# A change to a kernel

A Trainium2 kernel in Tile. Each change is traced through the code before it is run; then its result is given, and at the end why.

## The inputs

From the reference program:

~~~python
D_MODEL = 1024
BATCH = 1
SEQ = 512
DEPTH = 2
N_MIXERS = 2
N_POOL_LAYERS = (DEPTH + 1) // 2
N_ATTN_LAYERS = DEPTH // 2
ALPHA = (2.0 * DEPTH) ** 0.25
BETA = (8.0 * DEPTH) ** -0.25
LN_EPS = 1e-5
POOL_WINDOWS = (2, 4, 8, 16)
N_GROUPS = len(POOL_WINDOWS)
GROUP_W = D_MODEL // N_GROUPS
HEAD_DIM = 64
N_HEADS = D_MODEL // (2 * HEAD_DIM)
V_DIM = 2 * HEAD_DIM
D_ATTN = N_HEADS * V_DIM
Q_BLOCK = 128
NUM_BUCKETS = 32
MAX_EXACT = NUM_BUCKETS // 2
MAX_DISTANCE = 128
D_FF = ((int(math.ceil(8 * D_MODEL / 3)) + 255) // 256) * 256
kernel_name = "hybrid_pool_diffattn_deepnorm"
_drawn_inputs = setup_inputs
def setup_inputs(seed: int = 0) -> dict:
    key = jax.random.key(seed)
    ks = jax.random.split(key, 20)
    f32 = jnp.float32
    nrm = lambda k, s: jax.random.normal(k, s, f32)
    x = nrm(ks[0], (BATCH, SEQ, D_MODEL))
    pool_w = nrm(ks[1], (N_POOL_LAYERS, N_GROUPS, GROUP_W, GROUP_W)) * (GROUP_W ** -0.5) * BETA
    pool_scale = 1.0 + 0.02 * nrm(ks[2], (N_POOL_LAYERS, D_MODEL))
    w_qk = nrm(ks[3], (N_ATTN_LAYERS, D_MODEL, 2 * D_ATTN)) * (D_MODEL ** -0.5)
    w_v = nrm(ks[4], (N_ATTN_LAYERS, D_MODEL, D_ATTN)) * (D_MODEL ** -0.5) * BETA
    w_qkv = jnp.concatenate([w_qk, w_v], axis=-1)
    w_o = nrm(ks[5], (N_ATTN_LAYERS, D_ATTN, D_MODEL)) * (D_ATTN ** -0.5) * BETA
    lam_p = 0.1 * nrm(ks[6], (N_ATTN_LAYERS, 4, HEAD_DIM))
    subln_g = 1.0 + 0.02 * nrm(ks[7], (N_ATTN_LAYERS, V_DIM))
    rel_table = 0.5 * nrm(ks[8], (NUM_BUCKETS, N_HEADS))
    w_gate = nrm(ks[9], (DEPTH, D_MODEL, D_FF)) * (D_MODEL ** -0.5) * BETA
    w_up = nrm(ks[10], (DEPTH, D_MODEL, D_FF)) * (D_MODEL ** -0.5) * BETA
    w_down = nrm(ks[11], (DEPTH, D_FF, D_MODEL)) * (D_FF ** -0.5) * BETA
    ln_mix_g = 1.0 + 0.02 * nrm(ks[12], (DEPTH, D_MODEL))
    ln_mix_b = 0.02 * nrm(ks[13], (DEPTH, D_MODEL))
    ln_ffn_g = 1.0 + 0.02 * nrm(ks[14], (DEPTH, D_MODEL))
    ln_ffn_b = 0.02 * nrm(ks[15], (DEPTH, D_MODEL))
    return {"x": x, "pool_w": pool_w, "pool_scale": pool_scale, "w_qkv": w_qkv, "w_o": w_o,
            "lam_p": lam_p, "subln_g": subln_g, "rel_table": rel_table, "w_gate": w_gate,
            "w_up": w_up, "w_down": w_down, "ln_mix_g": ln_mix_g, "ln_mix_b": ln_mix_b,
            "ln_ffn_g": ln_ffn_g, "ln_ffn_b": ln_ffn_b}
def setup_inputs(seed=0):
    import zlib
    import numpy as np
    out = dict(_drawn_inputs(seed))
    spreads = {}
    factors = {'pool_scale': 8.0, 'subln_g': 8.0}
    for name, (base, spread) in spreads.items():
        noise = np.random.default_rng([zlib.crc32(name.encode()), seed]).standard_normal(out[name].shape)
        drawn = base * np.exp(spread * noise) if base else spread * noise
        out[name] = __import__('jax').numpy.asarray(drawn.astype(out[name].dtype))
    for name, factor in factors.items():
        out[name] = (out[name] * factor).astype(out[name].dtype)
    return out
~~~

## The kernel

This version passes the check below. Parts that the changes do not touch are left out, as marked.

~~~python
import math
from contextlib import ExitStack
import ml_dtypes
import numpy as np
import concourse.bass as bass
import concourse.tile as tile
from concourse import mybir
from concourse._compat import with_exitstack
from concourse.masks import make_identity
F32 = mybir.dt.float32
F32R = mybir.dt.float32r
BF16 = mybir.dt.bfloat16
AF = mybir.ActivationFunctionType
ALU = mybir.AluOpType
P = 128
S = 512
D = 1024
FF = 2816
DEPTH = 2
KB = D // P
SB = S // P
FB = FF // P
HEADS = 8
HD = 64
WINDOWS = (2, 4, 8, 16)
GW = D // 4
ALPHA = (2.0 * DEPTH) ** 0.25
EPS = 1e-5
LAMBDA_INIT = 0.8 - 0.6 * math.exp(-0.3 * 1)
NUM_BUCKETS = 32
MAX_EXACT = 16
MAX_DISTANCE = 128
MASKED = -1.0e30
LINE = 640
NEAR = 512
BAND = 144
OFF = [0, 128, 384, 768]
AOFF = [896, 256, 640, 0]
AW = 1408
NSC = 1280
WBUFS = 6
RAWS = 5
HALF = FB // 2
DOWN = ("P1", "Q5", "P6", "Q3", "P7", "P2", "Q4")
SPLIT = (3, 4, 5, 6, 7, 8, 9, 10)
EARLY = (1, 0)
PRE = SPLIT[:2]
SUMS = 3
SPARED = {2: 6, 3: 7, 4: 9}
ORDER = "f0 f1 f2 f3 f4 f5 p3 p4 p5 p6 p7 p8 p9 p10".split()
def units(layer):
    todo = [(u[0], int(u[1:])) for u in ORDER]
    return [u for u in todo if u[0] == "p" or u[1] >= EARLY[layer]]
def lookahead(k, p):
    return 4 if k in PRE or p in ("P1", "Q5", "P6") and k < 6 else 5
GATE = ("P1", "Q5", "P6", "Q3", "P7", "P2", "Q4")
BEGUN = ("P6", "Q5", "P7", "Q3", "Q4")
PAIRS = [(0, 2), (2, 2), (4, 2), (6, 2), (8, 2), (10, 1)]
@with_exitstack
def trunk(ctx, tc, x, wall, pscale, lam_p, subln, table, lng, lnb, band, first, onehot, out):
    nc = tc.nc
    keep = ctx.enter_context(tc.tile_pool(name="keep", bufs=1))
    ps = ctx.enter_context(tc.tile_pool(name="ps", bufs=8, space=bass.MemoryType.PSUM))
    dram = ctx.enter_context(tc.tile_pool(name="dram", bufs=1, space=bass.MemoryType.DRAM))
    def bank(name):
        return ps.tile([P, 512], F32, tag="bank", name=name)
    xt = keep.tile([P, 2, 2, KB, 256], F32R, name="xt")
    def region(name):
        return keep.tile([P, 8192], F32R, tag="region", name=name)
    pooled = region("pooled").rearrange("p (i k t) -> p i k t", i=2, k=KB)
    ph, pl = pooled[:, 0], pooled[:, 1]
    def weight_pair(name):
        return tuple(
            keep.tile([P, 1024], F32R, tag=f"w{q}", name=f"{name}{q}", bufs=WBUFS) for q in "hl"
        )
    first_pair = weight_pair("pw0")
    res = keep.tile([P, SB, D], F32, name="res")
    def load_x(s):
        for d in range(2):
            c = slice(d * 512, (d + 1) * 512)
            nc.sync.dma_start(out=res[:, s, c], in_=x[s * P : (s + 1) * P, c])
    parts = {}
    raws = {}
# ... lines 84 to 88 left out
    def rows_of_ffn(layer, c):
        g = list(range(c, c + 2 * EARLY[layer]))
        g += [c + 4 * k + i for k in PRE for i in (0, 3)]
        for kind, i in units(layer):
            g += [c + 2 * i + j for j in range(2)] if kind == "f" else [c + 4 * i + j for j in range(4)]
        return g + list(range(c + 2 * FB, c + 3 * FB))
    order_of_rows = (
        [vrow[0], vrow[0] + 1, vrow[3], vrow[3] + 1, qrow, qrow + 1, vrow[0], vrow[0] + 1]
        + [qrow + 2, qrow + 3, vrow[2], vrow[2] + 1]
        + list(range(qrow + 4, qrow + 2 * HEADS))
    )
    rows_of_wall = [0, 1] + rows_of_ffn(0, 2)
    attn = len(rows_of_wall)
    rows_of_wall += order_of_rows + list(range(qrow + 2 * HEADS, qrow + 3 * HEADS))
    rows_of_wall += rows_of_ffn(1, qrow + 3 * HEADS)
    total = len(rows_of_wall)
    added = {attn + 6 + r: vrow[1] + r for r in range(2)}
    by_dma = {attn + c for c in (9, *range(12, 24))}
    def fetch(upto):
        while fetched[0] < min(upto, total):
            c = fetched[0]
            raws[c] = keep.tile([P, 1024], F32, tag="raw", name=f"raw{c}", bufs=RAWS)
            nc.sync.dma_start(out=raws[c], in_=wall[rows_of_wall[c]])
            if c in added:
                nc.gpsimd.dma_start(out=raws[c], in_=wall[added[c]], accum_op=ALU.add)
            fetched[0] += 1
    def split(dst_h, dst_l, src, scale=1.0, low=None):
        if scale != 1.0:
            nc.scalar.mul(dst_h, src, scale)
            nc.vector.scalar_tensor_tensor(
                dst_l, src, scale, dst_h.bitcast(F32), op0=ALU.mult, op1=ALU.subtract
            )
        else:
            nc.scalar.copy(dst_h, src)
            (low or nc.vector).tensor_tensor(dst_l, src, dst_h.bitcast(F32), op=ALU.subtract)
    def ready(upto, low=None):
        while divided[0] < min(upto, total):
            c = divided[0]
# ... lines 127 to 139 left out
    def weights(c):
        ready(c + 1)
        return parts[c]
    def mm3(acc, a, b, start, stop):
        (ah, al), (bh, bl) = a, b
        nc.tensor.matmul(acc, ah, bh, start=start, stop=False)
        nc.tensor.matmul(acc, ah, bl, start=False, stop=False)
        nc.tensor.matmul(acc, al, bh, start=False, stop=stop)
    ident = keep.tile([P, P], F32, name="ident")
    make_identity(nc, ident)
    mhalf = keep.tile([P, 1], F32, name="mhalf")
    nc.gpsimd.memset(mhalf, -0.5)
    eps_t = keep.tile([P, 1], F32, name="eps_t")
    nc.gpsimd.memset(eps_t, EPS)
    gT = keep.tile([P, 2 * DEPTH, KB], F32, name="gT")
    bT = keep.tile([P, 2 * DEPTH, KB], F32, name="bT")
    def x_at(k, lo, hi):
        if hi - lo > 256:
            return tuple(xt[:, :, i, k, :] for i in range(2))
        a = lo // 256
        return tuple(xt[:, a, i, k, lo - 256 * a : hi - 256 * a] for i in range(2))
    def wide(acc, lo, hi):
        return acc.rearrange("p (a b) -> p a b", a=2) if hi - lo > 256 else acc[:, lo:hi]
    gbs = {}
    def load_gb(n):
        gb = keep.tile([P, 2, D], F32, tag="gb", name=f"gb{n}")
        nc.sync.dma_start(out=gb[:, 0, :], in_=lng[n : n + 1, :].broadcast_to([P, D]))
        nc.sync.dma_start(out=gb[:, 1, :], in_=lnb[n : n + 1, :].broadcast_to([P, D]))
        gbs[n] = gb
    def residual(s, d, acc, scale=ALPHA):
        z = res[:, s, d * 512 : (d + 1) * 512]
        nc.vector.scalar_tensor_tensor(z, z, scale, acc, op0=ALU.mult, op1=ALU.add)
    stats = {}
    def stat(n, s, d):
        if (n, s) not in stats:
            stats[n, s] = keep.tile([P, 2, 6], F32, tag="st", name=f"st{n}_{s}", bufs=4)
        nc.vector.bn_stats(stats[n, s][:, d, :], res[:, s, d * 512 : (d + 1) * 512])
    scales = {}
    def spread_of(n, s):
        mv = keep.tile([P, 2], F32, tag="mv", name=f"mv{n}_{s}", bufs=2)
        nc.vector.bn_aggr(mv, stats.pop((n, s)))
        rs = keep.tile([P, 1], F32, tag="rs", name=f"rs{n}_{s}", bufs=2)
        nc.vector.tensor_scalar(rs, mv[:, 1:2], scalar1=EPS, scalar2=None, op0=ALU.add)
        nc.gpsimd.tensor_tensor(rs, rs, mhalf, op=ALU.pow)
        scales[n, s] = (mv, rs)
    def norm(n, s, done=None):
        if (n, s) not in scales:
            spread_of(n, s)
        mv, rs = scales.pop((n, s))
        z = res[:, s, :]
        if not done:
            nc.vector.tensor_scalar(
                z, z, scalar1=mv[:, 0:1], scalar2=rs, op0=ALU.subtract, op1=ALU.mult
            )
            return
        gb = gbs[n]
        halves = [slice(d * 512, (d + 1) * 512) for d in range(2)]
        for c in halves:
            nc.vector.scalar_tensor_tensor(
                z[:, c], z[:, c], mv[:, 0:1], gb[:, 0, c], op0=ALU.subtract, op1=ALU.mult
            )
        for c in halves:
            nc.vector.scalar_tensor_tensor(
                z[:, c], z[:, c], rs, gb[:, 1, c], op0=ALU.mult, op1=ALU.add
            )
            done(s, c)
    def affine(n, s):
        z = res[:, s, :]
        gb = gbs[n]
        nc.vector.tensor_tensor(z, z, gb[:, 0, :], op=ALU.mult)
        nc.vector.tensor_tensor(z, z, gb[:, 1, :], op=ALU.add)
    turns = {}
    def transposed(n, s):
        turns[n, s] = [bank(f"pt{n}_{s}_{i}") for i in range(2)]
        for kk in range(KB):
            nc.tensor.transpose(
                turns[n, s][kk // 4][:, kk % 4 * P : (kk % 4 + 1) * P],
                res[:, s, kk * P : (kk + 1) * P],
                ident,
            )
    def turned(n, s, kept=None):
        for i, pt in enumerate(turns.pop((n, s))):
            if kept:
                y = kept[i][:, :, s % 2 * P : (s % 2 + 1) * P]
            else:
                y = keep.tile([P, 4, P], F32, tag="y", name=f"y{n}_{s}_{i}", bufs=2)
# ... lines 226 to 236 left out
    def turned_apart(n, s):
        o = (s % 2) * P
        pts = turns.pop((n, s))
        ys = [
            keep.tile([P, 4, P], F32, tag="y", name=f"y{n}_{s}_{i}", bufs=2) for i in range(2)
# ... lines 242 to 245 left out
        def affine_of(i, k):
            kk = 4 * i + k
            return pts[i][:, k * P : (k + 1) * P], bT[:, n, kk : kk + 1], gT[:, n, kk : kk + 1]
        def in_full(i):
            for k in range(4):
                a, bias, scale = affine_of(i, k)
                nc.vector.tensor_scalar(
                    ys[i][:, k, :], a, scalar1=scale, scalar2=bias, op0=ALU.mult, op1=ALU.add
                )
        for k in range(4):
# ... lines 256 to 260 left out
        for i in (1, 0):
            nc.vector.tensor_tensor(ls[i], ys[i], hs[i].bitcast(F32), op=ALU.subtract)
    def turn(n, s):
        transposed(n, s)
        turned(n, s)
    flip, flipped = transposed, turned
    def two_rows(c):
        return wall[vrow[c] : vrow[c] + 2].rearrange("r p t -> p r t")
    talls = []
    def tall_step(step):
        if step == 0:
            talls.append(keep.tile([P, 2, D], F32, tag="gb", name="tall"))
            nc.sync.dma_start(out=talls[0], in_=two_rows(0))
        else:
            nc.gpsimd.dma_start(out=talls[0], in_=two_rows(step), accum_op=ALU.add)
    lines = dram.tile([HEADS, LINE], F32, name="lines")
    ctx.enter_context(tc.manual_schedule())
    with tc.tile_pool(name="pool", bufs=1) as pp:
        bnd = pp.tile([P, 4, BAND], BF16, name="bnd")
        nc.scalar.dma_start(out=bnd, in_=band)
        load_x(0)
        d0 = pp.tile([16, 4, 16], F32, name="d0")
        nc.scalar.dma_start(out=d0, in_=first)
        scrow = pp.tile([1, D], F32, name="scrow")
# ... lines 285 to 291 left out
        tb = pp.tile([33, HEADS], F32, name="tb")
        nc.gpsimd.memset(tb, MASKED)
        nc.sync.dma_start(out=tb[:32, :], in_=table)
        oh_ = pp.tile([33, NEAR], F32, name="oh_")
# ... lines 296 to 298 left out
        fh = pp.tile([P, 4, 256], F32R, name="fh")
        bh = pp.tile([P, 4, 512], F32R, name="bh")
        fl = pp.tile([P, 4, 256], F32R, name="fl")
# ... lines 302 to 308 left out
        )
        def split_x(s, d, low=None):
            c = slice(d * 512, (d + 1) * 512)
            split(xnh[:, s, c], xnl[:, s, c], res[:, s, c], low=low)
        one = pp.tile([1, P], F32R, name="one")
        nc.gpsimd.memset(one.bitcast(F32), 1.0)
        sch = pp.tile([1, D], F32R, name="sch")
        scl = pp.tile([1, D], F32R, name="scl")
# ... lines 317 to 329 left out
        def scale_weights(c):
            raw = raws[c]
            for j in range(2):
                r = raw[:, j * 512 : (j + 1) * 512].rearrange("p (k e) -> p k e", k=2)
                nc.vector.tensor_tensor(
                    r,
                    r,
                    scb[c][:, j * GW : (j + 1) * GW].unsqueeze(1).to_broadcast([P, 2, GW]),
                    op=ALU.mult,
                )
        def pool_weights(c):
            h, l = weight_pair(f"pw{c}") if c else first_pair
            split(h, l, raws.pop(c))
            pw.append((h, l))
            divided[0] += 1
        mm = nc.tensor.matmul
        def xk(t, s, k):
            return t[:, s, k * P : (k + 1) * P]
        made = {(0, g): bank(f"pool0_{g}") for g in range(4)}
        def spread():
            for c in range(2):
                scb.append(bank(f"sc{c}"))
                cc = slice(c * 512, (c + 1) * 512)
                mm(scb[c], one, sch[:, cc], start=True, stop=False)
                mm(scb[c], one, scl[:, cc], start=False, stop=True)
        def low(t, ks):
            parts = ((xnh, fh), (xnh, fl), (xnl, fh)) if t == 0 else ((xnh, bh), (xnl, bh))
            for d in range(2):
                for e, (a, b) in enumerate(parts):
                    for k in ks[4 * d : 4 * d + 4]:
                        g = k // 2
                        mm(
                            made[0, g][:, (k % 2) * 256 : (k % 2 + 1) * 256],
                            xk(a, t, k), b[:, g, 0:256], start=t == e == k % 2 == 0,
                            stop=t == 1 and e == 1 and k % 2 == 1, skip_group_check=True,
                        )
        def high(blocks, ks):
            for s in blocks:
                c = (3 - s) * P
                for k in ks:
                    g = k // 2
                    o = made[1, g][:, (k % 2) * 256 : (k % 2 + 1) * 256]
                    b = bh[:, g, c : c + 256]
                    mm(o, xk(xnh, s, k), b, start=s == 1 and k % 2 == 0, stop=False)
                    mm(o, xk(xnl, s, k), b, start=False, stop=s == 3 and k % 2 == 1)
        def split_pooled(half, *groups):
            for g in groups:
                c = slice(half * 256, (half + 1) * 256)
                split(
                    ph[:, 2 * g : 2 * g + 2, c],
                    pl[:, 2 * g : 2 * g + 2, c],
                    made[half, g].rearrange("p (k t) -> p k t", k=2),
                )
# ... lines 383 to 400 left out
        def summed(s, *ds):
            for d in ds:
                residual(s, d, mixes[s][d])
                stat(0, s, d)
# ... lines 405 to 433 left out
        tbh = pp.tile([33, HEADS], F32R, name="tbh")
        tbl = pp.tile([33, HEADS], F32R, name="tbl")
        ohr = pp.tile([33, NEAR], F32R, name="ohr")
        line = pp.tile([HEADS, LINE], F32, name="line")
        far = pp.tile([HEADS, 1], F32, name="far")
# ... lines 439 to 473 left out
    ROWS = [slice(k, k + n) for k, n in PAIRS]
    def ffn(layer, late):
        n = 2 * layer + 1
        final = n == 2 * DEPTH - 1
# ... lines 478 to 482 left out
        with tc.tile_pool(name=f"ffn{layer}", bufs=1) as fp:
            hid = fp.tile([P, FB, S], F32, name=f"hid{layer}")
            xs = region(f"xs{layer}").rearrange("p (m i k t) -> p m i k t", m=4, i=2, k=4)
            order = [k + j * HALF for k in range(HALF) for j in range(2)]
            tsum = dram.tile([4, len(PAIRS), P, 1024], F32, name=f"tsum{layer}")
            ssum = dram.tile([P, 2, 2, HALF, 256], F32, name=f"ssum{layer}")
            def block(i, b):
                if PAIRS[i][1] == 2:
                    return wall[down + 4 * i + b]
                return wall[down + 20 + b // 2][:, (b % 2) * 512 : (b % 2 + 1) * 512]
# ... lines 493 to 496 left out
            def fetch_item(j):
                p, i = items[j]
                w = 512 * PAIRS[i][1]
                t = keep.tile([P, 1024], F32, tag="raw", name=f"r{layer}_{j}", bufs=RAWS)[:, :w]
                src = {"P1": 0, "P2": 2, "Q3": 3}
                if p in src:
                    nc.sync.dma_start(out=t, in_=block(i, src[p]))
                else:
                    m = {"Q5": 0, "P6": 3, "P7": 1, "Q4": 2}[p]
                    nc.sync.dma_start(out=t, in_=tsum[m, i, :, :w])
                drops[j] = t
            def refill():
                while held[0] < RAWS:
                    if fetched[0] < c1:
                        fetch(fetched[0] + 1)
                    elif fetched_items[0] < len(items):
                        fetch_item(fetched_items[0])
                        fetched_items[0] += 1
                    else:
                        return
                    held[0] += 1
            chunks, number, steps = [], {}, []
            def step(kind, j):
                if kind == "cast" and steps and steps[-1][0] == "low":
                    steps.insert(len(steps) - 1, (kind, j))
                else:
                    steps.append((kind, j))
            def plain_chunk(key, c):
                number[key] = len(chunks)
                chunks.append((c, ()))
                step("cast", number[key])
                step("low", number[key])
            row = [c0]
            def rows(count):
                row[0] += count
                return range(row[0] - count, row[0])
            def plain_chunks(f):
                for i, c in enumerate(rows(2)):
                    plain_chunk((f, i), c)
# ... lines 536 to 572 left out
            def advance(upto, strict=False):
                upto = min(upto, len(chunks))
                while not all(j in finished for j in range(upto)):
                    kind, j = steps.pop(1 if strict and steps[0][1] >= upto else 0)
                    c, pair = chunks[j]
                    refill()
                    t = raws[c]
                    if kind == "sum":
                        tt(t, raws[pair[0]], raws[pair[1]], op=ALU.add)
                    elif kind == "cast":
                        halves[j] = weight_pair(f"g{layer}_{j}")
                        nc.scalar.copy(halves[j][0], t)
                    else:
                        h, l = halves[j]
                        tt(l, t, h.bitcast(F32), op=ALU.subtract)
                        finished.add(j)
                    for d in set((c,) + pair):
                        if uses[d] == (kind, j):
                            raws.pop(d)
                            held[0] -= 1
            def ahead(upto):
                advance(upto)
                if upto > len(chunks):
                    prepare(upto - len(chunks), upto - len(chunks))
            def product(acc, j, lo, hi, apart=None):
                h, l = halves[j]
                if apart:
                    for i, (w, e, ks) in enumerate(apart):
                        for k in ks:
                            nc.tensor.matmul(
                                wide(acc, lo, hi), (h, l)[w][:, k * P : (k + 1) * P],
                                x_at(k, lo, hi)[e], start=i == 0 and k == ks[0],
                                stop=i == len(apart) - 1 and k == ks[-1],
                            )
                    return
                for k in range(KB):
                    mm3(
                        wide(acc, lo, hi),
                        (h[:, k * P : (k + 1) * P], l[:, k * P : (k + 1) * P]),
                        x_at(k, lo, hi),
                        k == 0,
                        k == KB - 1,
                    )
            def gated(f, pg, pu):
                sg = keep.tile([P, S], F32, tag="y", name=f"sg{layer}_{f}", bufs=2)
                nc.scalar.activation(sg, pg, AF.Silu)
                tt(hid[:, f, :], sg, pu, op=ALU.mult)
            def quarter(a, i, b):
                return xt[:, a, i, 4 * b : 4 * b + 4, :]
            def spare(row):
                return hid[:, row : row + 2, :].rearrange("p r (a t) -> p (r a) t", a=2)
            def sums_of_x():
                r0, r1, r2, r3 = spare(3), spare(14), spare(5), spare(16)
                def whole(t, a, b):
                    tt(t, quarter(a, 0, b).bitcast(F32), quarter(a, 1, b).bitcast(F32), op=ALU.add)
                def high(m, t):
                    nc.scalar.copy(xs[:, m, 0], t)
                def low(m, t):
                    tt(xs[:, m, 1], t, xs[:, m, 0].bitcast(F32), op=ALU.subtract)
# ... lines 632 to 657 left out
            def term_slice(k):
                return slice(k % 2 * 512, (k % 2 + 1) * 512)
            def load_terms(k):
# ... lines 661 to 669 left out
                else:
                    t = keep.tile([P, 2, 2, 512], F32, tag="gb", name=f"b{layer}_{k}")
# ... lines 672 to 675 left out
            def sum_terms(k):
                t = terms.pop(k)
                tt(t[:, 1, 1], t[:, 0, 0], t[:, 1, 1], op=ALU.add)
                tt(t[:, 1, 0], t[:, 1, 1], t[:, 1, 0], op=ALU.add)
                yield
                dst = tsum[:, k // 2, :, term_slice(k)].rearrange("(j r) p t -> p j r t", j=2)
                for j in range(2):
                    nc.scalar.dma_start(out=dst[:, j], in_=t[:, j])
                if k + 2 < HALF - 1 and k != 1:
                    load_terms(k + 2)
                if k == HALF - 2:
                    load_terms(HALF - 1)
            summed_rows = [0]
            behind = []
            def weight_sums():
                g = sum_terms(summed_rows[0])
                summed_rows[0] += 1
                next(g)
                behind.append(g)
            def sum_hidden(k):
                first, second = hid[:, k, :256], hid[:, k, 256:]
                a12, a22 = hid[:, k + HALF, :256], hid[:, k + HALF, 256:]
                u = fp.tile([P, 2, 256], F32, tag="u", name=f"u{layer}_{k}", bufs=1)
                v = fp.tile([P, 2, 2, 256], F32R, tag="v", name=f"v{layer}_{k}", bufs=1)
                tt(u[:, 0, :], first, second, op=ALU.subtract)
                tt(second, second, a22, op=ALU.subtract)
                tt(u[:, 1, :], a12, first, op=ALU.subtract)
                tt(u[:, 1, :], u[:, 1, :], second, op=ALU.add)
                yield
                nc.scalar.copy(v[:, :, 0, :], u)
                yield
                tt(v[:, :, 1, :], u, v[:, :, 0, :].bitcast(F32), op=ALU.subtract)
                yield
                nc.scalar.dma_start(out=ssum[:, :, :, k, :], in_=v.bitcast(F32))
            def catch_up():
                for g in list(behind):
                    if next(g, g) is g:
                        behind.remove(g)
            def split_item(j):
                w = 512 * PAIRS[items[j][1]][1]
                h, l = (t[:, :w] for t in weight_pair(f"d{layer}_{j}"))
                split(h, l, drops.pop(j))
                made[j] = (h, l)
            def left(j):
# ... lines 720 to 725 left out
                else:
                    q = slice(r.start + HALF, r.stop + HALF)
                    src = {
                        "P1": hid[:, r, :256], "Q5": hid[:, r, 256:], "P6": hid[:, r, :256],
                        "P2": hid[:, q, :256], "Q4": hid[:, q, 256:],
                    }[p]
                    if p == "P6":
                        tt(src, hid[:, r, 256:], src, op=ALU.subtract)
                    split(t[:, 0], t[:, 1], src)
                made[j] += (t[:, 0], t[:, 1])
            def prepare(upto, lefts):
                while prepared[0] < min(upto, len(items)):
                    refill()
                    split_item(prepared[0])
                    held[0] -= 1
                    prepared[0] += 1
                while prepared[1] < min(lefts, len(items)):
                    left(prepared[1])
                    prepared[1] += 1
# ... lines 745 to 748 left out
            def both(t):
                return t.rearrange("p (f t) -> p f t", f=2)
            def half_product(acc, j, left, start, stop, high_first=False):
                h, l = halves[j]
                xh, xl = left
                terms_of = ((h, xh), (h, xl), (l, xh))
                places = [(f, kk) for f in range(2) for kk in range(4)]
                if high_first:
                    todo = [(f, kk, w, x) for w, x in terms_of for f, kk in places]
                else:
                    todo = [(f, kk, w, x) for f, kk in places for w, x in terms_of]
                for i, (f, kk, w, x) in enumerate(todo):
                    c = slice((4 * f + kk) * P, (4 * f + kk + 1) * P)
                    nc.tensor.matmul(
                        acc[:, f * 256 : (f + 1) * 256], w[:, c], x[:, kk, :],
                        start=start and i == 0,
                        stop=stop and i == len(todo) - 1,
                        skip_group_check=True,
                    )
            lefts = {
                "P1": [quarter(0, i, 0) for i in range(2)],
                "P2": [quarter(0, i, 1) for i in range(2)],
                "Q4": [quarter(1, i, 1) for i in range(2)],
            }
            for m, p in enumerate(("Q5", "P6", "P7", "Q3")):
                lefts[p] = [xs[:, m, i] for i in range(2)]
            ks = [range(4 * b, 4 * b + 4) for b in range(2)]
            by_part = [(0, 0, range(KB)), (0, 1, range(KB)), (1, 0, range(KB))]
            by_half = [(0, 0, ks[0]), (1, 0, ks[0]), (0, 0, ks[1]), (1, 0, ks[1])]
            by_half += [(0, 1, ks[1]), (0, 1, ks[0])]
            halved = [(w, e, ks[b]) for b in range(2) for w, e in ((0, 0), (1, 0), (0, 1))]
            pre_g = {k: fp.tile([P, S], F32, name=f"g{layer}_{k}") for k in PRE}
            pre_a = {}
            ready_first = 2 * early + 2 * len(PRE) + (early == 0)
            for lo in (0, 256):
                for f in range(early):
                    for i in range(2):
                        way = None
                        if layer == 0 and not lo:
                            way = by_part if f or i else by_half
                        elif layer == 0 and f == i == 0:
                            way = halved
                        product(accs[f][i], number[f, i], lo, lo + 256, way)
                        if not lo and (f, i) in late:
                            late[f, i]()
                        if not lo:
                            advance(ready_first, True)
                    if lo:
                        advance(2 * f + 8)
                        gated(order[f], *accs[f])
                        affine(n - 1, f)
                        catch_up()
                        weight_sums()
                        if f == 1:
                            behind.append(sum_hidden(0))
                if not lo:
                    for k in PRE:
                        pre_a[k], b = bank(f"A{layer}_{k}"), bank(f"B{layer}_{k}")
                        g = both(pre_g[k])
                        half_product(pre_a[k], number[k, 0, "pair"], lefts["P1"], True, False, True)
                        advance(ready_first, True)
                        if (k, "P1") in late:
                            late[k, "P1"]()
                        nc.scalar.copy(g, both(pre_a[k]))
                        half_product(b, number[k, 5, "pair"], lefts["P2"], True, True, True)
                        if (k, "P2") in late:
                            late[k, "P2"]()
                        tt(g, both(b), g, op=ALU.add)
                        next(sums)
                    bankB = b
            def plain(f):
                k = f // 2
                j = number[f, 0]
                a = (bank(f"g{layer}_{f}"), bank(f"u{layer}_{f}"))
                for i in range(2):
                    product(a[i], j + i, 0, S, by_part if f == i == 0 else None)
                    ahead(j + i + 5)
                    if f >= SUMS:
                        next(sums, None)
                    catch_up()
                gated(order[f], *a)
                if f < SB:
                    affine(n - 1, f)
                if f % 2 or f == 0:
                    weight_sums()
                if f == 3:
                    load_terms(3)
                if f % 2 and k not in SPARED:
                    behind.append(sum_hidden(k))
            def strassen(k):
                names = {"P1": "A", "P6": "A", "P7": "A", "Q4": "A", "Q5": "C", "Q3": "C", "P2": "B"}
                begun = k in PRE
                banks = {"A": pre_a[k] if begun else bank(f"A{layer}_{k}"), "C": bank(f"C{layer}_{k}")}
                banks["B"] = bankB
                rows = hid[:, k : k + HALF + 1 : HALF, :]
                first, second = rows[:, :, :256], rows[:, :, 256:]
                def tile_of(i):
                    return keep.tile([P, S], F32, tag="y", name=f"sg{layer}_{k}_{i}", bufs=2)
# ... lines 847 to 849 left out
                for p in BEGUN if begun else GATE:
                    acc = banks[names[p]]
                    j = number[k, GATE.index(p), "pair"]
                    half_product(
                        acc, j, lefts[p], p in ("P1", "Q5"), p in ("Q4", "Q3", "P2")
                    )
                    acc = both(acc)
                    if p == "P1":
                        nc.scalar.copy(both(bankB), acc)
                    elif p == "Q5":
                        nc.scalar.copy(second, acc)
                    elif p == "P6":
                        nc.scalar.copy(first, acc)
                    elif p == "Q3":
                        tt(first, acc, first, op=ALU.subtract)
                    elif p == "P7":
                        tt(second, second, acc, op=ALU.subtract)
                    elif p == "P2":
                        g0 = tile_of(0)
                    else:
# ... lines 870 to 872 left out
                    catch_up()
                    if p == "Q3":
                        behind.extend(sum_hidden(i) for i in SPARED if SPARED[i] == k)
                    if p == "P2":
                        nc.scalar.activation(both(g0), acc, AF.Silu)
                    elif p == "Q4":
                        tt(first, both(g0), first, op=ALU.mult)
                        tt(second, both(g1), second, op=ALU.mult)
                if k < HALF - 1:
                    weight_sums()
                if k not in SPARED:
                    behind.append(sum_hidden(k))
            for kind, i in units(layer):
                (plain if kind == "f" else strassen)(i)
            if final:
                load_gb(n)
            while behind:
                catch_up()
            fetched[0] = divided[0] = c1 + FB
            def store(s, c):
                nc.sync.dma_start(out=out[s * P : (s + 1) * P, c], in_=res[:, s, c])
            def add_to(s, d, acc, scale=1.0, op=ALU.add):
                z = res[:, s, d * 512 : (d + 1) * 512]
                nc.vector.scalar_tensor_tensor(z, z, scale, acc, op0=ALU.mult, op1=op)
            def multiply(j, accs, which):
                p, i = items[j]
                wh, wl, h, l = made[j]
                first = p in ("P1", "Q5", "P2") and i == 0
                last = i == len(PAIRS) - 1
                m = PAIRS[i][1]
                for s in which:
                    for k in range(m):
                        r = slice(s * P, (s + 1) * P)
                        c = slice(k * 512, (k + 1) * 512)
                        for e, (x, y) in enumerate(((h, wh), (h, wl), (l, wh))):
                            nc.tensor.matmul(
                                accs[s], x[:, k, r], y[:, c],
                                start=first and k == 0 and e == 0,
                                stop=last and k == m - 1 and e == 2,
                                skip_group_check=True,
                            )
            tail = len(PAIRS) if final else 3
            banks = {}
            done = store if final else None
            for p in DOWN:
                j0 = DOWN.index(p) * len(PAIRS)
                if p in ("P2", "Q4") and not final:
                    tall_step(0 if p == "P2" else 1)
                if p in ("P1", "Q5", "P2"):
                    banks[p] = [bank(f"{p}_{layer}_{s}") for s in range(2)]
                accs = banks[{"P1": "P1", "Q5": "Q5", "Q3": "Q5", "P2": "P2"}.get(p, "P1")]
                together = len(PAIRS) - (tail if p == "Q4" else 0)
                for i in range(together):
                    j = j0 + i
                    prepare(j + 5, j + 4)
                    if p == "Q4":
                        if i == together - 1:
                            prepare(len(items), len(items))
                            ready(c1 + FB + 2)
                        for s in range(2):
                            if i == s:
                                spread_of(n, s)
                            if i == s + 1:
                                norm(n, s)
                    if (p, i) == ("Q4", 2) and not final:
                        tall_step(2)
                    multiply(j, accs, range(2))
                for s in range(2):
                    if p == "P1":
                        add_to(s, 0, accs[s], ALPHA)
                    elif p == "Q5":
                        add_to(2 + s, 1, accs[s], ALPHA)
                    elif p == "P6":
                        add_to(s, 1, accs[s], ALPHA, op=ALU.subtract)
                    elif p == "Q3":
                        add_to(s, 1, accs[s])
                        stat(n, s, 1)
                    elif p == "P7":
                        add_to(2 + s, 1, accs[s], op=ALU.subtract)
                        stat(n, 2 + s, 1)
                    elif p == "P2":
                        add_to(s, 0, accs[s])
                        stat(n, s, 0)
                    elif p == "Q4":
                        if s == 0 and not final:
                            turn(n, 0)
                        for i in range(len(PAIRS) - tail, len(PAIRS)):
                            if final and s == 0:
                                prepare(j0 + i + 5, j0 + i + 5)
                                if i == 1:
# ... lines 963 to 969 left out
                        spread_of(n, 2 + s)
                        if final and s == 0:
                            norm(n, 1, done)
                        norm(n, 2 + s, done)
                        if not final:
                            if s == 0:
                                turn(n, 1)
                            ready(c1 + FB + 3 + s)
            base[0] = c1 + FB
    def attention():
        n = 2
        with tc.tile_pool(name="attn", bufs=1) as ap:
            lp = ap.tile([P, 4, HD], F32, tag="bias", name="lp", bufs=2)
# ... lines 983 to 986 left out
            gcol = ap.tile([P, 1], F32, name="gcol")
            nc.sync.dma_start(out=gcol, in_=subln.rearrange("o p -> p o"))
            ones = ap.tile([P, P], F32R, name="ones")
            nc.gpsimd.memset(ones.bitcast(F32), 1.0)
            nlam = ap.tile([P, 1], F32, name="nlam")
            vals = ap.tile([P, SB, D], F32, name="vals")
# ... lines 993 to 996 left out
            def quarter_tile(tag, name):
                if tag[0] == "p":
                    t = ap.tile([P, NSC], F32, tag=tag, name=name)
                else:
                    t = ap.tile([P, AW], F32R, tag=tag, name=name).bitcast(F32)
                return t[:, :1024].rearrange("p (k t) -> p k t", k=4)
            r0, r1, r2, r3 = (quarter_tile(t, f"r{t}") for t in ("p0", "p1", "ah", "al"))
            def scalars():
                lj = ap.tile([P, HD], F32, name="lj")
                le = ap.tile([P, 2], F32, name="le")
# ... lines 1007 to 1031 left out
            def take(count):
                c = where[0]
                where[0] += count
                return [weights(c + i) for i in range(count)]
# ... lines 1036 to 1051 left out
            def part(half, side, s):
                return vals[:, 2 * half + s, side * 512 : (side + 1) * 512]
            def split_values(h):
                vh = ap.tile([P, SB, P], F32R, tag="vh", name=f"vh{h}")
                vl = ap.tile([P, SB, P], F32R, tag="vl", name=f"vl{h}")
                split(vh, vl, vals[:, :, h * P : (h + 1) * P])
                vs[h] = (vh, vl)
            def query(acc, w):
                wh, wl = w
                for k in range(KB):
                    mm3(
                        wide(acc, 0, S),
                        (wh[:, k * P : (k + 1) * P], wl[:, k * P : (k + 1) * P]),
                        x_at(k, 0, S),
                        k == 0,
                        k == KB - 1,
                    )
            def split_query(h, nm, acc):
                if h == 0:
                    tags = (("sqh", F32R), ("sql", F32R)) if nm == "q" else (("sq", F32), ("rso", F32))
                    hh, ll = (ap.tile([P, S], d, tag=t, name=f"{nm}{t}") for t, d in tags)
                    if nm == "k":
                        hh, ll = hh.bitcast(F32R), ll.bitcast(F32R)
                else:
                    hh, ll = (slots[6 if nm == "q" else 7][:, i, :] for i in range(2))
                split(hh, ll, acc, -(HD**-0.5) if nm == "q" else 1.0)
                qk[h, nm] = (hh, ll)
            def load_bias(h):
                t = ap.tile([P, S], F32, tag="bias", name=f"bias{h}", bufs=2)
                row = lines[h : h + 1, :]
                nc.sync.dma_start(
                    out=t,
                    in_=bass.AP(
                        tensor=row.tensor,
                        offset=row.offset + 1,
                        ap=[[1, P], [1, S]],
                    ),
                )
                biases[h] = t
            def start_scores(h):
                soft[h] = [ap.tile([P, NSC], F32, tag=f"p{c}", name=f"p{c}_{h}") for c in range(2)]
                mn = ap.tile([P, 4, 2], F32, tag="mn", name=f"mn{h}", bufs=2)
                sm = ap.tile([P, 4, 2], F32, tag="sm", name=f"sm{h}", bufs=2)
                w1 = ap.tile([P, 4], F32, tag="w1", name=f"w1_{h}", bufs=2)
                mid[h] = (mn, sm, w1)
# ... lines 1097 to 1130 left out
            def combine(h, q):
                _, sm, w1 = mid[h]
                p0, p1 = soft[h]
                r = slice(OFF[q], OFF[q] + (q + 1) * P)
                nc.vector.reciprocal(sm[:, q, :], sm[:, q, :])
                nc.vector.tensor_scalar(
                    p1[:, r], p1[:, r], scalar1=sm[:, q, 1:2], scalar2=nlam,
                    op0=ALU.mult, op1=ALU.mult,
                )
                nc.vector.scalar_tensor_tensor(
                    p0[:, r], p0[:, r], sm[:, q, 0:1], p1[:, r], op0=ALU.mult, op1=ALU.add
                )
            def transposed(h):
                a = soft.pop(h)[0]
                for nb, ks in enumerate(((0,), (3, 1), (2,))):
                    pt = bank(f"at{h}_{nb}")
                    o = 0
                    for k in ks:
                        for q in range(k, SB):
                            nc.tensor.transpose(
                                pt[:, o : o + P],
                                a[:, OFF[q] + k * P : OFF[q] + (k + 1) * P],
                                ident,
                            )
                            o += P
                    at = AOFF[ks[0]] + (P if ks[0] == 3 else 0)
                    split(ah[:, at : at + o], al[:, at : at + o], pt[:, :o])
            def mix(h):
# ... lines 1159 to 1169 left out
                sq = ap.tile([P, S], F32, tag="sq", name=f"sq{h}")
                sh = ap.tile([P, S], F32R, tag="sqh", name=f"sqh{h}")
                sl = ap.tile([P, S], F32R, tag="sql", name=f"sql{h}")
# ... lines 1173 to 1175 left out
            def root(h):
                acc, sh, sl = outs[h]
                ss = bank(f"ss{h}")
                nc.tensor.matmul(ss, ones, sh, start=True, stop=False)
                nc.tensor.matmul(ss, ones, sl, start=False, stop=True)
                rs = ap.tile([P, S], F32, tag="rso", name=f"rso{h}")
                nc.scalar.activation(rs, ss, AF.Ln, bias=eps_t, scale=1.0 / (2 * HD))
                nc.scalar.activation(rs, rs, AF.Exp, scale=-0.5)
                outs[h] = (acc, rs)
            def scaled(h):
                acc, rs = outs[h]
                nc.vector.scalar_tensor_tensor(rs, acc, gcol, rs, op0=ALU.mult, op1=ALU.mult)
                oh, ol = (slots[h if h < 6 else 16 + h][:, i, :] for i in range(2))
                split(oh, ol, rs)
                outs[h] = (oh, ol)
            def gather(part, s, ws, between=lambda: None):
                acc = [bank(f"wo{part}_{s}_{d}") for d in range(2)]
                for js in ((0,), (1,), (2,), (3,)) if (part, s) == (0, 3) else (range(3), (3,)):
# ... lines 1194 to 1205 left out
            def whole_x(t, a, b):
                nc.vector.tensor_tensor(
                    t, xt[:, a, 0, 4 * b : 4 * b + 4].bitcast(F32),
                    xt[:, a, 1, 4 * b : 4 * b + 4].bitcast(F32), op=ALU.add,
                )
            def high(m, t):
                nc.scalar.copy(sums[:, m, 0], t)
            def low(m, t):
                nc.vector.tensor_tensor(
                    sums[:, m, 1], t, sums[:, m, 0].bitcast(F32), op=ALU.subtract
                )
            def combined(t, a, b, op):
                nc.vector.tensor_tensor(t, a, b, op=op)
            def pair_of(name, raw):
                h, l = weight_pair(name)
                split(h, l, raw)
                return h, l
# ... lines 1223 to 1284 left out
            ah, al = (ap.tile([P, AW], F32R, tag=t, name=t) for t in ("ah", "al"))
# ... lines 1286 to 1288 left out
            for h in range(HEADS):
# ... lines 1290 to 1301 left out
                if h > 0:
# ... lines 1303 to 1314 left out
                    if h == 1:
                        w = take(2)
                        for r in range(2):
                            values("Q3", r, vc, w[r])
                        for s in range(2):
                            combined(part(0, 1, s), vc[s], part(0, 1, s), ALU.subtract)
# ... lines 1321 to 1363 left out
                    stat(n, s, d)
                spread_of(n, s)
                if s > 0:
                    turn(n, s - 1)
                norm(n, s)
                ready(where[0] + (min(s + 1, WBUFS - 4) if s < 3 else 4))
            base[0] = where[0]
    def later(n, s):
        return lambda: turn(n, s)
    ffn(0, {(PRE[0], "P1"): later(0, 2), (PRE[1], "P1"): later(0, 3)})
    attention()
    ffn(1, {(PRE[0], "P2"): later(2, 3)})
def buckets(rel):
    nn = np.maximum(rel, 0)
    nf = np.maximum(nn, 1).astype(np.float32)
    large = MAX_EXACT + (
        np.log(nf / np.float32(MAX_EXACT)) / np.float32(math.log(MAX_DISTANCE / MAX_EXACT))
        * np.float32(NUM_BUCKETS - MAX_EXACT)
    ).astype(np.int32)
    return np.where(nn < MAX_EXACT, nn, np.minimum(large, NUM_BUCKETS - 1))
def constants():
    i = np.arange(P)[:, None]
    t = np.arange(256)[None, :]
    band = np.zeros((P, 4, BAND), np.float32)
    first = np.zeros((16, 4, 16), np.float32)
# ... lines 1389 to 1399 left out
def layout(w):
    def cols(m, width):
        k, n = m.shape
        return m.reshape(k // P, P, n // width, width).transpose(2, 1, 0, 3)
    pieces = []
    pw = w["pool_w"][0].reshape(4, 2, P, GW)
    pieces.append(pw.reshape(2, 2, 2, P, GW).transpose(0, 3, 1, 2, 4).reshape(2, P, 1024))
    def ffn(layer):
        g = cols(w["w_gate"][layer], P)
        u = cols(w["w_up"][layer], P)
        for k in range(HALF):
            f = [k, k + HALF]
            if k in SPLIT:
                halves = [m[f][:, :, h : h + 4] for m, h in ((g, 0), (u, 0), (u, 4), (g, 4))]
                pieces.append(np.stack(halves).transpose(0, 2, 1, 3, 4).reshape(4, P, 1024))
            else:
                pieces.append(np.stack([g[f], u[f]], 1).reshape(4, P, 1024))
        d = w["w_down"][layer].reshape(2, HALF, P, 2, 512)
        for k, n in PAIRS:
            q = d[:, k : k + n].transpose(0, 3, 2, 1, 4)
            if n == 2:
                pieces.append(q.reshape(4, P, 1024))
            else:
                pieces.append(q.reshape(2, 2, P, 512).transpose(0, 2, 1, 3).reshape(2, P, 1024))
    ffn(0)
    qkv = w["w_qkv"][0]
    q = cols(qkv[:, :D], P).reshape(HEADS, P, 1024)
# ... lines 1427 to 1435 left out
def kernel(**inputs):
# ... lines 1437 to 1460 left out
    args = [
        nc.dram_tensor(n, a.shape, mybir.dt.from_np(a.dtype), kind="ExternalInput").ap()
        for n, a in arrays.items()
    ]
    args.append(nc.dram_tensor("out", (S, D), F32, kind="ExternalOutput").ap())
# ... lines 1466 to 1470 left out
~~~

## The check

Each version is built for the chip and then run in the instruction-level simulator with its race detector on. The run must end, and the outputs must be finite and agree with the reference within bounds. A version can fail by a data race, a semaphore race, a deadlock, NaN or inf, wrong values, a read of memory that it has not written, or a refusal by the build. The simulator fills memory that was never written with NaN and refuses most reads of bytes that still belong to an earlier tile. Tile gives a tile its slot at its first write; tiles of one tag take their slots in the order in which the code first writes them, while other ready work may be reordered; a deadlock over slots is found when the kernel is built. The race detector takes semaphore waits and drains, with what follows from them, as order. Queue order serves between TensorE's matmuls and transposes, except in the row-tile case below; on another engine it does not order a compute instruction's write after an earlier compute instruction's read, whatever the distance. It also counts as data races, when nothing orders them, two engines on one PSUM bank and 32-partition quadrant, reads included; two matmuls from different row tiles of one tiling mode into one bank and quadrant; and two Pool instructions in which different Q7 cores both read or both write the same 16 partitions, the cores being counted from each operand's start partition. A wait on an engine's compute instruction covers its earlier compute instructions. Most reads of SBUF or PSUM bytes last written under another tensor's name are refused, padding included.

## Change 1, to the kernel above

~~~diff
--- before.py
+++ after.py
@@ -43,16 +43,17 @@
 HALF = FB // 2
 DOWN = ("P1", "Q5", "P6", "Q3", "P7", "P2", "Q4")
 SPLIT = (3, 4, 5, 6, 7, 8, 9, 10)
-EARLY = (1, 0)
-PRE = SPLIT[:2]
-SUMS = 3
-SPARED = {2: 6, 3: 7, 4: 9}
+EARLY = (2, 1)
+PRE = SPLIT[:1]
+SUMS = 2
+SPARED = {2: 6, 3: 8}
 ORDER = "f0 f1 f2 f3 f4 f5 p3 p4 p5 p6 p7 p8 p9 p10".split()
 def units(layer):
     todo = [(u[0], int(u[1:])) for u in ORDER]
     return [u for u in todo if u[0] == "p" or u[1] >= EARLY[layer]]
 def lookahead(k, p):
-    return 4 if k in PRE or p in ("P1", "Q5", "P6") and k < 6 else 5
+    return 4 if k in PRE else 6 if k > 4 else 4 if p in ("P1", "Q5", "P6") else 5
+AFFINE = {("P6", 2): (0, 1), ("P6", 3): (1, 1), ("Q3", 1): (2, 0), ("Q3", 2): (3, 0)}
 GATE = ("P1", "Q5", "P6", "Q3", "P7", "P2", "Q4")
 BEGUN = ("P6", "Q5", "P7", "Q3", "Q4")
 PAIRS = [(0, 2), (2, 2), (4, 2), (6, 2), (8, 2), (10, 1)]
@@ -203,11 +204,12 @@
                 z[:, c], z[:, c], rs, gb[:, 1, c], op0=ALU.mult, op1=ALU.add
             )
             done(s, c)
-    def affine(n, s):
-        z = res[:, s, :]
+    def affine(n, s, d=None):
+        c = slice(0, D) if d is None else slice(d * 512, (d + 1) * 512)
+        z = res[:, s, c]
         gb = gbs[n]
-        nc.vector.tensor_tensor(z, z, gb[:, 0, :], op=ALU.mult)
-        nc.vector.tensor_tensor(z, z, gb[:, 1, :], op=ALU.add)
+        nc.vector.tensor_tensor(z, z, gb[:, 0, c], op=ALU.mult)
+        nc.vector.tensor_tensor(z, z, gb[:, 1, c], op=ALU.add)
     turns = {}
     def transposed(n, s):
         turns[n, s] = [bank(f"pt{n}_{s}_{i}") for i in range(2)]
@@ -779,6 +781,11 @@
             halved = [(w, e, ks[b]) for b in range(2) for w, e in ((0, 0), (1, 0), (0, 1))]
             pre_g = {k: fp.tile([P, S], F32, name=f"g{layer}_{k}") for k in PRE}
             pre_a = {}
+            products = [0]
+            def turn_late():
+                products[0] += 1
+                if products[0] in late:
+                    late[products[0]]()
             ready_first = 2 * early + 2 * len(PRE) + (early == 0)
             for lo in (0, 256):
                 for f in range(early):
@@ -789,14 +796,14 @@
                         elif layer == 0 and f == i == 0:
                             way = halved
                         product(accs[f][i], number[f, i], lo, lo + 256, way)
-                        if not lo and (f, i) in late:
-                            late[f, i]()
+                        if not lo:
+                            turn_late()
                         if not lo:
                             advance(ready_first, True)
                     if lo:
                         advance(2 * f + 8)
                         gated(order[f], *accs[f])
-                        affine(n - 1, f)
+                        affine(n - 1, f, f // 2)
                         catch_up()
                         weight_sums()
                         if f == 1:
@@ -807,12 +814,10 @@
                         g = both(pre_g[k])
                         half_product(pre_a[k], number[k, 0, "pair"], lefts["P1"], True, False, True)
                         advance(ready_first, True)
-                        if (k, "P1") in late:
-                            late[k, "P1"]()
+                        turn_late()
                         nc.scalar.copy(g, both(pre_a[k]))
                         half_product(b, number[k, 5, "pair"], lefts["P2"], True, True, True)
-                        if (k, "P2") in late:
-                            late[k, "P2"]()
+                        turn_late()
                         tt(g, both(b), g, op=ALU.add)
                         next(sums)
                     bankB = b
@@ -828,7 +833,7 @@
                     catch_up()
                 gated(order[f], *a)
                 if f < SB:
-                    affine(n - 1, f)
+                    affine(n - 1, f, f // 2)
                 if f % 2 or f == 0:
                     weight_sums()
                 if f == 3:
@@ -884,8 +889,7 @@
                     behind.append(sum_hidden(k))
             for kind, i in units(layer):
                 (plain if kind == "f" else strassen)(i)
-            if final:
-                load_gb(n)
+            load_gb(n - 1)
             while behind:
                 catch_up()
             fetched[0] = divided[0] = c1 + FB
@@ -937,6 +941,10 @@
                     if (p, i) == ("Q4", 2) and not final:
                         tall_step(2)
                     multiply(j, accs, range(2))
+                    if (p, i) in AFFINE:
+                        affine(n - 1, *AFFINE[p, i])
+                        if final and (p, i) == list(AFFINE)[-1]:
+                            load_gb(n)
                 for s in range(2):
                     if p == "P1":
                         add_to(s, 0, accs[s], ALPHA)
@@ -1370,9 +1378,9 @@
             base[0] = where[0]
     def later(n, s):
         return lambda: turn(n, s)
-    ffn(0, {(PRE[0], "P1"): later(0, 2), (PRE[1], "P1"): later(0, 3)})
+    ffn(0, {3: later(0, 2), 5: later(0, 3)})
     attention()
-    ffn(1, {(PRE[0], "P2"): later(2, 3)})
+    ffn(1, {2: later(2, 3)})
 def buckets(rel):
     nn = np.maximum(rel, 0)
     nf = np.maximum(nn, 1).astype(np.float32)
~~~

### Trace

1. The hunks, in order.
 - Constants: `EARLY` becomes (2, 1), `PRE` becomes (3,), `SUMS` 2, `SPARED` {2: 6, 3: 8}. `lookahead` now returns 6 for k > 4. `AFFINE` is new.
 - `affine` takes a half `d` of `res[:, s]` and of the `gb` tile.
 - `turn_late` counts products and runs `late[count]`. The early loop and the `PRE` loop call it.
 - The early loop and `plain` now scale only half `f // 2`.
 - After the units, `load_gb(n - 1)` runs in both layers, on tag "gb" (one slot).
 - The down loop applies `AFFINE` after `multiply`, and the final layer then loads `gb` n.
 - The `late` dictionaries are keyed by count.

2. Is every half of `res` scaled exactly once, and before its residual? The units do (0,0), (1,0), (2,1), (3,1) for f = 0..3. `AFFINE` does (0,1), (1,1), (2,0), (3,0). That is all eight, with no repeats.
 - The P1 `add_to(s, 0, accs[s], ALPHA)` uses (0,0) and (1,0), done in the units.
 - Q5 uses (2,1) and (3,1), done in the units.
 - P6 ends with `add_to(s, 1, ..., ALPHA, op=ALU.subtract)`, after trips i = 2 and 3 scaled (0,1) and (1,1).
 - Halves (2,0) and (3,0) are scaled during Q3, before the Q4 pass.
 Every ALPHA addition shown follows its affine; Q4's own lines are partly left out.

3. Who holds the "gb" slot? The first gb n-1 tile serves f = 0..3. Then `if f == 3: load_terms(3)` may replace it, after `affine`. The reload must follow every term access.
 `weight_sums` calls in layer 0: early f = 0, 1; plain f = 3, 5; strassen k = 3..9. That is 2 + 2 + 7 = 11. Layer 1: early 0; plain 1, 3, 5; seven more: 11.
 The last generator starts at the end of k = 9 and finishes at the first `catch_up` of k = 10. So `load_gb(n - 1)` comes after all term accesses, although it stands before `while behind`.
 The remaining generators are `sum_hidden`, which do not touch "gb". In layer 0 `tall_step(0)` comes at P2, after ("Q3", 2). In layer 1 `load_gb(n)` comes at ("Q3", 2), after the affine. The single slot is handed on in program order.

4. Do the turns still come at a point that feeds their readers? In layer 0 the counts are f0: 1, 2; f1: 3, 4; P1: 5; P2: 6. So `turn(0, 2)` follows product 3 and `turn(0, 3)` product 5. Before, these were also products 3 and 5. In layer 1 `turn(2, 3)` follows product 2, as it did.
 Products with `lo` = 0 and the early P1 and P2 read only `xt[:, 0]`, tokens 0 to 255. The `lo` = 256 pass and the first `next(sums)` come after both turns. The transposes read `res` rows before any affine of those rows.

5. Are eight PSUM banks enough? Layer 0 has four accumulators, A3, B and a pair for a turn: 8 at most. Turn banks are read and released by `turned`. During `lo` = 256 the count is 4 + A3 + B = 6. Then plain has A3, B and two per f. The second `start` on an accumulator's other half clears bits and not data, as the Trainium skill's PSUM page states, so the finished first half survives. The creation of `accs` is left out; it is indexed by `range(early)`.

6. Do weight slots (`WBUFS` 6) run out? Layer 0 `ready_first` is 4 + 2 + 0 = 6: four pairs for f0 and f1, two for P1 and P2. All six fit. At `lo` = 256, f = 0, `advance(8)` needs two more, plus possibly a cast placed ahead of the last low. P1, P2 and f0 have freed four by then. Layer 1 starts with 2 + 2 = 4, which matches the final `ready(... 4)` of attention, and `advance(8)` follows four releases.

7. Does `lookahead` 6 overfill them? The call site is left out. If it follows `half_product` of chunk j, as in `plain`, chunks j+1..j+5 are held. `steps.insert(len(steps) - 1, ...)` can pull in the cast of j+6. If only that cast is pulled in, that makes six, with j released: exactly full. At k = 10 the last calls become `prepare(1)`..`prepare(5)`, with the remaining chunks: at most five pairs.

8. Does earlier preparing read unfinished `hid`? Items 0..4 are P1 with rows 0..9 of `hid[:, r, :256]`. k = 9 is complete before k = 10 begins, and `sum_hidden` changes only the second half. Row 10 is item 5, not reached. Item fetches reach about item 8, Q5 with i ≤ 2, whose `tsum` rows k ≤ 5 were stored long before.

9. Is there room for five lefts rather than four before the first `multiply`? The allocation in `left` is left out. The final Q4 pass uses its six lefts for s = 0 and then s = 1, so six can evidently be live there. Whether the early ones sit in memory that P2 or Q4 of k = 10 still reads cannot be read from the printed lines. This stays a residual risk.

10. `sum_hidden` has one `u` and one `v` slot, so generators need a lag of two `catch_up` calls. In layer 0, `sum_hidden(0)` is appended after early f = 1 and runs its four stages in plain f = 2 and 3. Then (1) is appended and runs in f = 4, 5. Row 2 starts after Q3 of k = 6: three stages in P7, P2, Q4 and the fourth at the next P1, ahead of `sum_hidden(6)` in the list. The previous generator ended at Q3. The same holds for row 3 at k = 8. Row 4 now starts at k = 5 and ends at its Q3. Rows 0..10 each occur once.

11. Are the sums of x complete in time? `next(sums)` ran 2 + 6 = 8 times; now 1 + 8 = 9, all before strassen(3). The body is partly left out, but the number of advances does not fall, and both turns precede the first one. The scratch rows 3..6 and 14..17 are first written as hidden values in strassen, after the last advance.

12. Legality: the half-wide `tensor_tensor` operands are SBUF fp32 on VectorE and start at the same partition. `pre_g` loses one tile, so space shrinks. The row order follows `EARLY` and `PRE` through `rows_of_ffn`.

13. Weighing: no printed line gives a fault. The riskiest new access is the affine with reloaded `gb` in the down loop, closed by the term count of step 3 and the half table of step 2. The unseen placement of lefts and the weight slots carry the remaining doubt. The forecast is a pass; a slot deadlock would be the likeliest alternative.

Verdict before the run: it passes the check (chance of passing: 71 in 100).

### Result

The version passed the check.

## Why change 1 passed

A near version read memory that it had not written, or went out of bounds:

~~~text
RuntimeError: Attempt to read data for sbuf tensor xs0_538 (id: 73) accessed memory that's potentially conflicting with
  - pooled_64 (line 70, id: 7)
~~~

From that version to this one:

~~~diff
--- before.py
+++ after.py
@@ -46,5 +46,5 @@
 EARLY = (2, 1)
 PRE = SPLIT[:1]
-SUMS = 3
+SUMS = 2
 SPARED = {2: 6, 3: 8}
 ORDER = "f0 f1 f2 f3 f4 f5 p3 p4 p5 p6 p7 p8 p9 p10".split()
@@ -53,5 +53,5 @@
     return [u for u in todo if u[0] == "p" or u[1] >= EARLY[layer]]
 def lookahead(k, p):
-    return 4 if k in PRE or p in ("P1", "Q5", "P6") else 5 if k < 10 else 6
+    return 4 if k in PRE else 6 if k > 4 else 4 if p in ("P1", "Q5", "P6") else 5
 AFFINE = {("P6", 2): (0, 1), ("P6", 3): (1, 1), ("Q3", 1): (2, 0), ("Q3", 2): (3, 0)}
 GATE = ("P1", "Q5", "P6", "Q3", "P7", "P2", "Q4")
~~~

The change most easily breaks in the count of `next(sums)` calls that fill `xs` before `strassen(3)` reads it through `lefts`. `PRE = SPLIT[:1]` leaves one `next(sums)` in the `PRE` loop where there were two. `SUMS = 2` makes up for it: `if f >= SUMS: next(sums, None)` runs twice each for f = 2, 3, 4, 5 in both layers, so 8 + 1 = 9 advances. The kernel before had 2 + 6 = 8, enough there.

The near version kept `SUMS = 3` with one `PRE` entry: 1 + 6 = 7. Its message says a read of `xs0` met bytes of `pooled`. Both come from `region(...)`, tag "region", one slot, so part of `xs0` had not been written and its bytes still belonged to `pooled`. The reader is likely a `half_product` of `strassen(3)`, which starts at "P6" through `BEGUN`; the message does not name it. The `lookahead` line also differs, but before k = 10 it paces only weight chunks and does not lead to a write of `xs`.

The deciding rule comes from the check: most reads of bytes last written under another tensor's name are refused. The body of `sums_of_x` is partly left out, so the exact advance that writes each slice is not shown.

On a chip. No chip run of this version is shown, and a pass in the simulator leaves that open.

The trace in hindsight. Step 11 decided it: 8 advances before, 9 now, all before `strassen(3)`; the near version's 7 is the count that fails. Step 13 instead named the reloaded `gb` as the riskiest access, which steps 2 and 3 do close. Step 7 rested on the left-out `lookahead` call site, step 9 on the left-out lines of `left`, step 11 partly on the left-out body of `sums_of_x`, and step 5 on the left-out creation of `accs`. The pass settles, for the simulator and the build, the doubts over the weight slots and over where the early lefts sit.

To carry over. When a change shortens a loop that also advances a generator filling a shared-slot tile, recount all the advances before the tile's first reader and compare with the count that passed.
